# A change to a kernel

A Trainium2 kernel in Tile for eight cores. Each change is traced through the code before it is run; then its result is given, and at the end why.

## The inputs

From the reference program:

~~~python
D_MODEL = 1024
BATCH = 1
SEQ = 1024
DEPTH = 1
CHUNK = 64
Q_BLOCK = 128
N_DIFF_HEADS = 4
DIFF_HEAD_DIM = 64
ATTN_WIDTH = N_DIFF_HEADS * 2 * DIFF_HEAD_DIM
SSM_WIDTH = D_MODEL - ATTN_WIDTH
SSM_GROUP_CH = 16
SSM_GROUPS = SSM_WIDTH // SSM_GROUP_CH
SSM_STATE = 64
MIX_WIDTH = ATTN_WIDTH + SSM_WIDTH
IN_PROJ_WIDTH = 3 * ATTN_WIDTH + SSM_WIDTH
N_EXPERT_GROUPS = 4
EXPERTS_PER_GROUP = 8
N_EXPERTS = N_EXPERT_GROUPS * EXPERTS_PER_GROUP
INNER_TOP_K = 2
D_EXPERT = D_MODEL // 2
MOE_BLOCK = 128
LN_EPS = 1e-5
RMS_EPS = 1e-5
kernel_name = "hymba_style_diffattn_s5_hiermoe_deepnorm"
~~~

The reference program's inputs, by name, type and shape, before any split over the cores:

~~~text
x: bfloat16 [1, 1024, 1024]
w_in: bfloat16 [1, 1024, 2048]
lam_q1: bfloat16 [1, 64]
lam_k1: bfloat16 [1, 64]
lam_q2: bfloat16 [1, 64]
lam_k2: bfloat16 [1, 64]
subln_g: bfloat16 [1, 128]
ssm_a_re: bfloat16 [1, 32, 64]
ssm_a_im: bfloat16 [1, 32, 64]
ssm_log_dt: bfloat16 [1, 32]
ssm_b_re: bfloat16 [1, 32, 64, 16]
ssm_b_im: bfloat16 [1, 32, 64, 16]
ssm_c_re: bfloat16 [1, 32, 16, 64]
ssm_c_im: bfloat16 [1, 32, 16, 64]
ssm_d: bfloat16 [1, 32, 16]
w_glu: bfloat16 [1, 512, 512]
b_glu: bfloat16 [1, 512]
w_out: bfloat16 [1, 1024, 1024]
ln1_g: bfloat16 [1, 1024]
ln1_b: bfloat16 [1, 1024]
w_router_group: bfloat16 [1, 1024, 4]
w_router_expert: bfloat16 [1, 1024, 32]
w_exp_gate: bfloat16 [1, 32, 1024, 512]
w_exp_up: bfloat16 [1, 32, 1024, 512]
w_exp_down: bfloat16 [1, 32, 512, 1024]
ln2_g: bfloat16 [1, 1024]
ln2_b: bfloat16 [1, 1024]
~~~

## The kernel

This version passes the check below. Parts that the changes do not touch are left out, as marked.

~~~python
import math
from contextlib import ExitStack
import concourse.bass as bass
from concourse import masks, mybir
from concourse.kernels.custom_comms.operand import get_peer_info
from concourse.libnrt import PhysicalAddress, logical_to_physical_core_id
BF = mybir.dt.bfloat16
F32 = mybir.dt.float32
U32 = mybir.dt.uint32
AF = mybir.ActivationFunctionType
ALU = mybir.AluOpType
AX = mybir.AxisListType
# ... lines 13 to 18 stand in the diff
I32 = mybir.dt.int32
def input_shard_spec():
    g = (None, C8)
    return {
        "ssm_a_re": g + (None,),
        "ssm_a_im": g + (None,),
        "ssm_log_dt": g,
        "ssm_b_re": g + (None, None),
        "ssm_b_im": g + (None, None),
        "ssm_c_re": g + (None, None),
        "ssm_c_im": g + (None, None),
        "ssm_d": g + (None,),
    }
def kernel(tc, ins, outs):
    nc = tc.nc
    out = outs[0]
    pid = nc.partition_id()
    with ExitStack() as top:
        E = top.enter_context
        E(nc.allow_non_contiguous_dma(reason="small parameter loads"))
        E(nc.allow_low_precision(reason="bf16 operands"))
        const = E(tc.sbuf_pool(name="const", bufs=1))
        wexp = E(tc.sbuf_pool(name="wexp", bufs=1))
        pst = ExitStack()
        psA = pst.enter_context(tc.psum_pool(name="psA", bufs=2))
        psB = pst.enter_context(tc.psum_pool(name="psB", bufs=4))
        def pA():
            return psA.tile([128, 1024], F32, name="pa", tag="pa")
        def pB(shape=(128, 512), dt=F32):
            return psB.tile(list(shape), dt, name="pb", tag="pb")
        V = nc.vector
        G = nc.gpsimd
        S = nc.scalar
        _n = [0]
        pool_ = [None]
        def st(shape, dt=F32):
            _n[0] += 1
            return pool_[0].tile(list(shape), dt, name=f"sp{_n[0]}")
        def tt(o, a, b, op, eng=V):
            eng.tensor_tensor(out=o, in0=a, in1=b, op=op)
        def ts(o, a, s1, op0, s2=None, op1=None, eng=V):
            if op1 is None:
                eng.tensor_scalar(out=o, in0=a, scalar1=s1, scalar2=None, op0=op0)
            else:
                eng.tensor_scalar(out=o, in0=a, scalar1=s1, scalar2=s2, op0=op0, op1=op1)
        wout = const.tile([128, 8, 1024], BF, name="wout")
        wglu = const.tile([128, 4, 512], BF, name="wglu")
        bglu = const.tile([128, 4], BF, name="bglu")
        wrt = const.tile([128, 8, 36], BF, name="wrt")
        subg = const.tile([128, 1], BF, name="subg")
        x_own = const.tile([128, 1024], BF, name="x_own")
# ... lines 70 to 76 stand in the diff
        hd = nc.dram_tensor("hd", [1024, 1024], BF)
        yd = nc.dram_tensor("yd", [1024, 1024], BF)
        early = ExitStack()
        ep = early.enter_context(tc.sbuf_pool(name="early", bufs=1))
        xstk = ExitStack()
        xp = xstk.enter_context(tc.sbuf_pool(name="xp", bufs=1))
        x_sb = [xp.tile([128, 1024], BF, name=f"x{t}") for t in range(8)]
        xv = ins["x"][0].rearrange("(t p) d -> t p d", p=128)
        wqk = ep.tile([128, 8, 128], BF, name="wqk")
        wv = ep.tile([128, 8, 128], BF, name="wv")
        wu = ep.tile([128, 8, 64], BF, name="wu")
        win = ins["w_in"][0].rearrange("(k p) n -> p k n", p=128)
        are = ep.tile([128, 2], BF, name="are")
        aim = ep.tile([128, 2], BF, name="aim")
        ldt = ep.tile([128, 2], BF, name="ldt")
# ... lines 92 to 96 left out
        for g2 in range(2):
            nc.sync.dma_start(out=ldt[64 * g2:64 * g2 + 64, :],
                              in_=ins["ssm_log_dt"][:, g2::2].to_broadcast([64, 2]))
# ... lines 100 to 107 left out
        ident = const.tile([128, 128], BF, name="ident")
        masks.make_identity(nc, ident[:])
        for t in range(1, 8):
            G.dma_start(out=x_sb[t][:], in_=xv[t])
        nc.scalar.dma_start(out=wu[:], in_=win[:, :, bass.ds(pid * 64 + 1536, 64)])
        nc.scalar.dma_start(out=wqk[:, :, 0:64], in_=win[:, :, bass.ds(pid * 64, 64)])
        nc.scalar.dma_start(out=wqk[:, :, 64:128], in_=win[:, :, bass.ds(pid * 64 + 512, 64)])
        nc.sync.dma_start(out=wv[:], in_=win[:, :, bass.ds((pid >> 1) * 128 + 1024, 128)])
        nc.sync.dma_start(out=wglu[:], in_=ins["w_glu"][0].rearrange("(q a) n -> q a n", a=4))
        nc.sync.dma_start(out=bglu[:], in_=ins["b_glu"][0].rearrange("(q a) -> q a", a=4))
        for i, n in enumerate(("lam_q1", "lam_k1", "lam_q2", "lam_k2")):
            nc.sync.dma_start(out=lamv[:, i], in_=ins[n][0:1, :].to_broadcast([128, 64]))
# ... lines 120 to 122 left out
        nc.sync.dma_start(out=x_own[:], in_=ins["x"][0, bass.ds(pid * 128, 128), :])
        nc.sync.dma_start(out=wout[:, 0:4], in_=ins["w_out"][0, 0:512].rearrange("(h d) n -> d h n", d=128))
        nc.sync.dma_start(out=wout[:, 4:8], in_=ins["w_out"][0, 512:1024].rearrange("(q a) n -> q a n", a=4))
        zero = const.tile([128, 256], BF, name="zero")
        nc.vector.memset(zero[:], 0.0)
        hist = []
        def bounded(i_):
# ... lines 130 to 134 left out
            hist.append(i_)
        for e in range(4):
            for dst, nm, kk in ((Gw, "w_exp_gate", 8), (Uw, "w_exp_up", 8), (Dw, "w_exp_down", 4)):
                src = ins[nm][0, bass.ds(pid + 8 * e, 1)].rearrange("o (k p) f -> p (o k) f", p=128)
                for hf in range(2):
                    ks = slice(hf * kk // 2, (hf + 1) * kk // 2)
                    bounded(nc.sync.dma_start(out=dst[:, e, ks], in_=src[:, ks]))
            if e == 1:
                for t in range(8):
                    bounded(nc.sync.dma_start(out=yd[t * 128:t * 128 + 128].rearrange("p (a b) -> p a b", a=4), in_=zero[:].unsqueeze(1).to_broadcast([128, 4, 256])))
            if e == 0:
                for i, n in enumerate(("ln1_g", "ln1_b")):
                    bounded(nc.sync.dma_start(out=lnb[:, i], in_=ins[n][0:1, :].to_broadcast([128, 1024])))
                for i, n in enumerate(("ln2_g", "ln2_b")):
                    for c in range(2):
                        nc.sync.dma_start(out=lnb2[c * 64:c * 64 + 64, i], in_=ins[n][0:1, c * 512:c * 512 + 512].to_broadcast([64, 512]))
        mrow = const.tile([1, 128], BF, name="mrow")
        G.memset(mrow[:, 0:64], 1.0)
        G.memset(mrow[:, 64:128], 0.0)
        mneg = const.tile([1, 128], BF, name="mneg")
        G.memset(mneg[:, 0:64], 0.0)
# ... lines 156 to 161 stand in the diff
        V.tensor_copy(pairm[:, 64:128], pairm[:, 0:64])
        nhalf = const.tile([128, 4], F32, name="nhalf")
        G.memset(nhalf[:], -0.5)
        triu = const.tile([128, 128], BF, name="triu")
        masks.make_upper_triangular(nc, triu[:], 1.0, diag=False)
        ones = const.tile([128, 128], BF, name="ones")
        G.memset(ones[:], 1.0)
        info = const.tile([128, 8, 4, 4], BF, name="info")
        G.iota(info[:, :, :, 0], pattern=[[128, 8], [0, 4]], base=0, channel_multiplier=0,
               allow_small_or_imprecise_dtypes=True)
        G.iota(info[:, :, :, 1], pattern=[[0, 8], [0, 4]], base=0, channel_multiplier=1,
               allow_small_or_imprecise_dtypes=True)
        G.memset(info[:, :, :, 2], 1.0)
        thr = const.tile([128, 4, 7], F32, name="thr")
        G.iota(thr[:], pattern=[[0, 4], [128, 7]], base=128, channel_multiplier=0, allow_small_or_imprecise_dtypes=True)
# ... lines 177 to 179 left out
        G.memset(qT[64:128, :], 0.0)
        G.memset(kT[64:128, :], 0.0)
        G.memset(kT[64:65, :], 1.0)
        vA = ep.tile([128, 8, 129], BF, name="vA")
        G.memset(vA[:, :, 128:129], 1.0)
# ... lines 185 to 187 left out
        m4 = st([64, 4], BF)
        G.memset(m4[:], 1.0)
        G.affine_select(out=m4[:], in_=m4[:], pattern=[[-16, 4]], compare_op=ALU.is_ge, fill=0.0, base=0, channel_multiplier=1)
        G.affine_select(out=m4[:], in_=m4[:], pattern=[[16, 4]], compare_op=ALU.is_ge, fill=0.0, base=15, channel_multiplier=-1)
        ABx = st([128, 2, 2, 9, 64], BF)
        CAx = st([128, 2, 2, 8, 64], BF)
        G.memset(ABx[:], 0.0)
        G.memset(CAx[:], 0.0)
        def xtr(t):
            tp = pB((128, 8, 128), BF)
            for k in range(8):
                nc.tensor.transpose(tp[:, k], x_sb[t][:, k * 128:(k + 1) * 128], ident[:])
            tcs = slice(t * 128, (t + 1) * 128)
            V.tensor_copy(xT[:, 0:4, tcs], tp[:, 0:4])
            S.copy(xT[:, 4:8, tcs], tp[:, 4:8])
        def proj_u(n):
            cs = slice(n * 512, (n + 1) * 512)
            u_ps = pB((64, 512))
            for k in range(8):
                nc.tensor.matmul(u_ps[:], lhsT=wu[:, k], rhs=xT[:, k, cs], start=(k == 0), stop=(k == 7))
            upv = u_ps[:].rearrange("p (c a q) -> p q a c", a=4, q=2)
            S.copy(u2[0:64, :, n * 64:(n + 1) * 64], upv[:, 1])
            V.tensor_copy(u2[64:128, :, n * 64:(n + 1) * 64], upv[:, 0])
        def proj_qk(n):
            cs = slice(n * 512, (n + 1) * 512)
            q_ps = pB()
            for k in range(8):
                nc.tensor.matmul(q_ps[:], lhsT=wqk[:, k], rhs=xT[:, k, cs], start=(k == 0), stop=(k == 7))
            S.copy(qT[0:64, cs], q_ps[0:64])
            S.copy(kT[0:64, cs], q_ps[64:128])
        def proj_v(t4):
# ... lines 219 to 224 left out
            S.copy(vA[:, t4 * 4:t4 * 4 + 4, 0:128], v_ps[:])
        def row_max(qb):
            nk = (qb + 1) * 128
            qs = slice(qb * 128, qb * 128 + 128)
# ... lines 229 to 235 left out
            V.tensor_reduce(out=nma[:, qb:qb + 1], in_=s1[:, 0:nk], axis=AX.X, op=ALU.max, negate=True)
        def max_row(t4):
            rw = pB((1, 512))
            for q4 in range(4):
                nc.tensor.matmul(rw[:, q4 * 128:q4 * 128 + 128], lhsT=nma[:, 4 * t4 + q4:4 * t4 + q4 + 1], rhs=ident[:],
                                 start=True, stop=True)
            S.copy(qT[64:65, t4 * 512:t4 * 512 + 512], rw[:])
        def scores(qb):
            nk = (qb + 1) * 128
            qs = slice(qb * 128, qb * 128 + 128)
# ... lines 246 to 251 left out
            S.activation(PT[:, 0:nk], s2_[:, 0:nk], AF.Exp, scale=0.125)
            return PT
        def values(qb, PT):
# ... lines 255 to 257 left out
            rs = ep2.tile([128, 1], F32, name="rs")
            V.reciprocal(rs[:], ops[:, 128:129])
            S.mul(o_all[:, qb], ops[:, 0:128], rs[:, 0:1])
        ET = mybir.EngineType
        msched = ExitStack()
        msched.enter_context(tc.manual_schedule(engines={ET.PE, ET.DVE, ET.Activation}))
        for t in range(4):
            xtr(t)
        dt_ = st([128, 2])
        S.activation(dt_[:], ldt[:], AF.Exp)
        er = st([128, 2])
        tt(er[:], are[:], dt_[:], ALU.mult)
        ei = st([128, 2])
        tt(ei[:], aim[:], dt_[:], ALU.mult)
        th = st([128, 2])
        S.activation(th[:], er[:], AF.Tanh, scale=0.5)
        mag = st([128, 4])
        S.activation(mag[:, 0:2], er[:], AF.Exp)
        S.activation(mag[:, 2:4], er[:], AF.Exp, scale=8.0)
        tn = st([128, 8])
        ts(tn[:, 0:2], ei[:], 1.0 / TWO_PI, ALU.mult)
        ts(tn[:, 2:4], ei[:], 1.0 / TWO_PI, ALU.mult, 0.25, ALU.add)
        ts(tn[:, 4:6], ei[:], 0.5 / TWO_PI, ALU.mult)
        ts(tn[:, 6:8], ei[:], 8.0 / TWO_PI, ALU.mult)
        tr = st([128, 8])
        ts(tr[:], tn[:], MAGIC, ALU.add, MAGIC, ALU.subtract)
        tf = st([128, 8])
        tt(tf[:], tn[:], tr[:], ALU.subtract)
        ang = ep.tile([128, 2, 2, 128], F32, name="ang")
        for gp in range(2):
            ts(ang[:, 0, gp], iota[:], tf[:, 6 + gp:7 + gp], ALU.mult)
            ts(ang[:, 1, gp], iota[:], tf[:, 6 + gp:7 + gp], ALU.mult, 0.25, ALU.add)
        angr = st([128, 2, 2, 128])
        ts(angr[:], ang[:], MAGIC, ALU.add, MAGIC, ALU.subtract)
        tt(ang[:], ang[:], angr[:], ALU.subtract)
        sc = st([128, 6])
        SINS = TWO_PI * (1.0 - 2.0e-7)
        S.activation(sc[:], tf[:, 0:6], AF.Sin, scale=SINS)
        EsEc = ang
        S.activation(EsEc[:], ang[:], AF.Sin, scale=SINS)
        sin1, cos1, sinh_ = sc[:, 0:2], sc[:, 2:4], sc[:, 4:6]
        pw = st([128, 2, 2, 9])
# ... lines 300 to 303 left out
        om = st([128, 2])
        ts(om[:], th[:], -1.0, ALU.mult, 1.0, ALU.add)
        V.reciprocal(om[:], om[:])
        em1 = st([128, 2])
        tt(em1[:], om[:], th[:], ALU.mult)
        ts(em1[:], em1[:], 2.0, ALU.mult)
        nr = st([128, 2])
        tt(nr[:], em1[:], cos1, ALU.mult)
        s2 = st([128, 2])
        tt(s2[:], sinh_, sinh_, ALU.mult)
        ts(s2[:], s2[:], 2.0, ALU.mult)
        tt(nr[:], nr[:], s2[:], ALU.subtract)
        ni = pw[:, 1, :, 1]
        den = st([128, 2])
        t0 = st([128, 2])
# ... lines 319 to 321 left out
        V.reciprocal(den[:], den[:])
# ... lines 323 to 381 left out
        def expand(X, x0, l0, src, neg_im, eng):
            prr = pw[:, 0, :, l0:l0 + 8].unsqueeze(3).to_broadcast(eshp)
            pri = pw[:, 1, :, l0:l0 + 8].unsqueeze(3).to_broadcast(eshp)
            prc = pwn[:, :, l0:l0 + 8].unsqueeze(3).to_broadcast(eshp) if neg_im else prr
            br_, bi_ = (src[:, ri].unsqueeze(2).to_broadcast(eshp) for ri in range(2))
# ... lines 387 to 391 left out
            for g2 in range(2):
                pr = slice(64 * g2, 64 * g2 + 64)
                for gp in range(2):
                    o = 16 * (2 * gp + g2)
                    for ri, l_, r_, op in ((0, a, b, ALU.subtract), (1, c, d, ALU.subtract if neg_im else ALU.add)):
                        if neg_im:
                            xo = X[pr, ri, gp, x0:x0 + 8].rearrange("p l (c b) -> p l b c", c=4)[:, :, o // 4:o // 4 + 4]
                            l_v, r_v = (v_[pr, gp].rearrange("p l (b c) -> p l b c", c=4) for v_ in (l_, r_))
                        else:
                            xo, l_v, r_v = X[pr, ri, gp, x0:x0 + 8, o:o + 16], l_[pr, gp], r_[pr, gp]
                        tt(xo, l_v, r_v, op, eng)
        expand(ABx, 1, 0, Bb, False, V)
        expand(CAx, 0, 1, Cc, True, G)
        xstk.close()
        sp = early.enter_context(tc.sbuf_pool(name="mid", bufs=1, reuse_waits="tile"))
        pool_[0] = sp
        ep2 = early.enter_context(tc.sbuf_pool(name="mid2", bufs=2, reuse_waits="tile"))
# ... lines 409 to 411 left out
        def pair(X, ri, gp, i):
            return X[:, ri, gp, i:i + 2].rearrange("p l c -> p (l c)")
        WBT = st([128, 2, 2, 4, 128], BF)
        for ri in range(2):
            for gp in range(2):
                wps = pB((128, 4, 128), BF)
                for m in range(4):
                    nc.tensor.transpose(wps[:, m], pair(ABx, ri, gp, 7 - 2 * m), ident[:])
                S.copy(WBT[:, ri, gp], wps[:])
# ... lines 421 to 435 left out
        tt(gin[:, 1], tc2[:], td[:], ALU.subtract)
# ... lines 437 to 440 left out
        gsc = st([128, 2, 2, 128])
        for ri in range(2):
            for gp in range(2):
                V.tensor_tensor_scan(out=gsc[:, ri, gp], data0=mag[:, 2 + gp:3 + gp].to_broadcast([128, 128]),
                                     data1=gin[:, ri, gp], initial=0.0, op0=ALU.mult, op1=ALU.add)
        Hp = st([128, 2, 2, 128], BF)
        G.memset(Hp[:, :, :, 0:1], 0.0)
        tt(ta[:], gsc[:, 0], ec, ALU.mult)
        tt(tb[:], gsc[:, 1], es, ALU.mult)
        tt(Hp[:, 0, :, 1:128], ta[:, :, 0:127], tb[:, :, 0:127], ALU.subtract)
# ... lines 451 to 462 left out
        idsw = st([128, 2, 64], BF)
        S.copy(idsw[:, 0].rearrange("p (c b) -> p c b", c=4), ident[:, 64:128].rearrange("p (b c) -> p c b", c=4))
        S.copy(idsw[:, 1].rearrange("p (c b) -> p c b", c=4), ident[:, 0:64].rearrange("p (b c) -> p c b", c=4))
        KT = st([128, 4, 128], BF)
        S.copy(KT[:, 1:4], kps[:, 1:4].rearrange("p d y c -> p d (y c)"))
        V.scalar_tensor_tensor(out=KT[:, 0], in0=idsw[:].rearrange("p y c -> p (y c)"), scalar=dcol[:, 0:1],
                               in1=kps[:, 0].rearrange("p y c -> p (y c)"), op0=ALU.mult, op1=ALU.add)
        z_r = const.tile([128, 2, 4, 64], BF, name="z_r")
        o_r = const.tile([128, 8, 128], BF, name="o_r")
        with tc.collective(replica_groups=RG, shared_outs=[z_r[:], o_r[:]], sems=2) as cc:
            s1_, s0 = cc.sems
# ... lines 474 to 476 left out
            pts.append(scores(2))
# ... lines 478 to 487 left out
            pts.append(scores(3))
# ... lines 489 to 494 left out
            S.activation(sq[:], yps[:], AF.Square)
            ts(sq[:], sq[:], 0.044715, ALU.mult, 1.0, ALU.add)
            tt(sq[:], sq[:], yps[:], ALU.mult)
            S.activation(sq[:], sq[:], AF.Tanh, scale=math.sqrt(2.0 / math.pi))
            V.scalar_tensor_tensor(out=zv, in0=sq[:], scalar=1.0, in1=yps[:], op0=ALU.add, op1=ALU.mult)
            i1 = cc.remote_dma_broadcast_einops(z_r[:].rearrange("p q c m -> p (q c m)"),
                                                zT[:].rearrange("p s k a -> p (s k a)"), remote_sem=s1_,
                                                rearrange="R (q c b) (S m) -> S (R b) (q c m)",
                                                sizes={"q": 2, "c": 4, "S": 8})
            for qb in range(3, 8):
                if qb < 7:
                    pts.append(scores(qb + 1))
                values(qb, pts[qb])
            lp = const.tile([128, 2, 64], F32, name="lp")
            ls = const.tile([128, 2], F32, name="ls")
            tt(lp[:], lamv[:, 0::2, :], lamv[:, 1::2, :], ALU.mult)
            V.tensor_reduce(out=ls[:], in_=lp[:], axis=AX.X, op=ALU.add)
            le = const.tile([128, 2], F32, name="le")
            S.activation(le[:], ls[:], AF.Exp)
            nlam = const.tile([128, 1], F32, name="nlam")
            tt(nlam[:], le[:, 1:2], le[:, 0:1], ALU.subtract)
            ts(nlam[:], nlam[:], -LAM_INIT, ALU.add)
            sg4 = const.tile([128, 1], F32, name="sg4")
            ts(sg4[:], subg[:], 4.0 * (1.0 - LAM_INIT), ALU.mult)
            hbglu = const.tile([128, 4], F32, name="hbglu")
            ts(hbglu[:], bglu[:], 0.5, ALU.mult)
            i0 = cc.remote_dma_broadcast_einops(o_r[:], o_all[:], remote_sem=s0, rearrange="R p S f -> S p R f")
            cc.wait_inc(s1_, i1, acquire=[z_r[:]])
            cc.wait_inc(s0, i0, acquire=[o_r[:]])
        msched.close()
        zr = z_r[:].rearrange("p q c (k a) -> p c k a q", a=4)
        sT = const.tile([128, 4, 16, 4, 2], BF, name="sT")
        for a2 in range(4):
# ... lines 528 to 530 left out
            t_g = const.tile([128, 16, 4, 2], BF, name=f"t_g{a2 % 2}", tag=f"t_g{a2 % 2}")
            S.activation(t_g[:], gps[:], AF.Tanh, scale=0.25, bias=hbglu[:, a2:a2 + 1])
            V.scalar_tensor_tensor(out=sT[:, a2], in0=t_g[:], scalar=1.0, in1=zr[:, a2], op0=ALU.add, op1=ALU.mult)
        early.close()
        pst.close()
        psL = E(tc.psum_pool(name="psL", bufs=8, reuse_waits="tile"))
        def pL(shape=(128, 512), dt=F32):
            return psL.tile(list(shape), dt, name="pl", tag="pl")
        def warm(n):
            wt = pL()
            for _ in range(n):
                nc.tensor.matmul(wt[:], lhsT=ident[:], rhs=wout[:, 0, 0:512], start=True, stop=True)
        late = ExitStack()
        lt = late.enter_context(tc.sbuf_pool(name="late", bufs=1, reuse_waits="tile"))
# ... lines 545 to 623 stand in the diff
            gpen = lt.tile([128, 4], F32, name="gpen")
            ts(gpen[:], iota[:, 0:4], gif[:, 0:1], ALU.not_equal, -1e30, ALU.mult)
            elm = lt.tile([128, 4, 8], F32, name="elm")
            tt(elm[:], lps[:, 4:36].rearrange("p (g e) -> p g e", g=4), gpen[:].unsqueeze(2).to_broadcast([128, 4, 8]), ALU.add)
# ... lines 628 to 722 stand in the diff
            ye = lt2.tile([128, 1024], BF, name="ye")
            for n in range(2):
                cs = slice(n * 512, n * 512 + 512)
                yp = pL()
                for hb in range(4):
                    nc.tensor.matmul(yp[:], lhsT=hid[:, hb], rhs=wsel(Dw, hb, cs), start=(hb == 0), stop=(hb == 3))
                if n == 0:
                    S.mul(ye[:, cs], yp[:], slc[:, 3:4])
                else:
                    ts(ye[:, cs], yp[:], slc[:, 3:4], ALU.mult)
            G.indirect_dma_start(out=yd[:], out_offset=bass.IndirectOffsetOnAxis(ap=isx[:, 0:1], axis=0), in_=ye[:],
# ... lines 734 to 753 stand in the diff
                rm8 = lt.tile([128, 8], F32, name="rm8")
                V.max(out=rm8[:], in_=rem[:])
                ri8 = lt.tile([128, 8], U32, name="ri8")
                V.max_index(out=ri8[:], in_max=rm8[:], in_values=rem[:])
                rif = lt.tile([128, 1], F32, name="rif")
                V.tensor_copy(rif[:], ri8[:, 0:1])
                rii = lt.tile([128, 1], I32, name="rii")
                V.tensor_copy(rii[:], rif[:])
                sel = lt.tile([128, 4], F32, name="sel")
                ts(sel[:], iota[:, 0:4], rif[:, 0:1], ALU.is_equal)
                step = lt.tile([128, 4], F32, name="step")
                ts(step[:], sel[:], -128.0, ALU.mult)
                tt(pos4[:], pos4[:], step[:].unsqueeze(1).to_broadcast([128, 8, 4]), ALU.add)
                tt(rem[:, 0:4], rem[:, 0:4], step[:], ALU.add)
# ... lines 768 to 774 stand in the diff
                wx = lt.tile([128, 8], F32, name="wx")
                V.tensor_reduce(out=wx[:], in_=wsl[:], axis=AX.X, op=ALU.add)
                infx = lt.tile([128, 8, 4], BF, name="infx")
# ... lines 778 to 785 stand in the diff
                wx_ = lambda W_, k, c: W_[:, bass.ds(ereg, 1), k, c].rearrange("p o f -> p (o f)")
                down(wx_, gate_up(wx_, xe), isx, slc)
# ... lines 788 to 808 stand in the diff
                sp = pL((128, 2))
                nc.tensor.matmul(sp[:], lhsT=pairm[:], rhs=mv[:], start=True, stop=True)
                ms = lt.tile([128, 2], F32, name=f"ms{h}")
                V.tensor_copy(ms[:], sp[:])
                vr = lt.tile([128, 1], F32, name=f"vr{h}")
                V.scalar_tensor_tensor(out=vr[:], in0=ms[:, 0:1], scalar=ms[:, 0:1], in1=ms[:, 1:2], op0=ALU.mult, op1=ALU.subtract)
# ... lines 815 to 840 stand in the diff
~~~

## The check

Each version is built for the chip and then run in the instruction-level simulator with its race detector on. The run must end, and the outputs must be finite and agree with the reference within bounds. A version can fail by a data race, a semaphore race, a deadlock, NaN or inf, wrong values, a read of memory that it has not written, or a refusal by the build. The simulator fills memory that was never written with NaN and refuses most reads of bytes that still belong to an earlier tile. Tile gives a tile its slot at its first write; tiles of one tag take their slots in the order in which the code first writes them, while other ready work may be reordered; a deadlock over slots is found when the kernel is built.

## Change 1, to the kernel above

~~~diff
--- before.py
+++ after.py
@@ -13,6 +13,8 @@
 RG = [list(range(8))]
 C8 = ("core_a", "core_b", "hbm")
 ALPHA = 2.0 ** 0.25
+ALPHA_HI = 1.1875
+ALPHA_LO = ALPHA - ALPHA_HI
 LAM_INIT = 0.8 - 0.6 * math.exp(0.0)
 MAGIC = 12582912.0
 TWO_PI = 2.0 * math.pi
@@ -70,7 +72,6 @@
         lamv = const.tile([128, 4, 64], BF, name="lamv")
         lnb = const.tile([128, 2, 1024], BF, name="lnb")
         lnb2 = const.tile([128, 2, 512], BF, name="lnb2")
-        hres = const.tile([128, 2, 512], BF, name="hres")
         Gw = wexp.tile([128, 4, 8, 512], BF, name="Gw")
         Uw = wexp.tile([128, 4, 8, 512], BF, name="Uw")
         Dw = wexp.tile([128, 4, 4, 1024], BF, name="Dw")
@@ -156,6 +157,14 @@
         G.memset(mneg[:, 64:128], -30000.0)
         iota = const.tile([128, 128], F32, name="iota")
         G.iota(iota[:], pattern=[[1, 128]], base=0, channel_multiplier=0, allow_small_or_imprecise_dtypes=True)
+        ares = const.tile([128, 2, 128], BF, name="ares")
+        rsel = const.tile([128, 2, 2, 192], BF, name="rsel")
+        G.memset(rsel[:], 0.0)
+        for i, c_ in enumerate((ALPHA_HI, ALPHA_LO)):
+            S.mul(ares[:, i], ident[:], 4.0 * c_)
+            S.mul(rsel[:, :, i, 64:128], ident[:].rearrange("p (h m) -> p h m", h=2), c_)
+        iota8 = const.tile([128, 128, 8], BF, name="iota8")
+        G.iota(iota8[:], pattern=[[1, 128], [0, 8]], base=0, channel_multiplier=0, allow_small_or_imprecise_dtypes=True)
         pairm = const.tile([128, 128], F32, name="pairm")
         tt(pairm[:, 0:64], ident[:, 0:64], ident[:, 64:128], ALU.add)
         ts(pairm[:, 0:64], pairm[:, 0:64], 0.5, ALU.mult)
@@ -545,79 +554,88 @@
         hbf = lt.tile([128, 1024], BF, name="hbf")
         stg = ExitStack()
         lt = stg.enter_context(tc.sbuf_pool(name="stg1", bufs=1, reuse_waits="tile"))
+        msched = ExitStack()
+        msched.enter_context(tc.manual_schedule(engines={ET.PE, ET.DVE, ET.Activation}))
+        mix = [pL() for _ in range(2)]
+        for n in range(2):
+            cs = slice(n * 512, n * 512 + 512)
+            for i in range(2):
+                nc.tensor.matmul(mix[n][:], lhsT=ares[:, i], rhs=x_own[:, cs], start=(i == 0), stop=False)
+            for i in range(4, 8):
+                nc.tensor.matmul(mix[n][:], lhsT=sT[:, i - 4].rearrange("p k a q -> p (k a q)"), rhs=wout[:, i, cs],
+                                 start=False, stop=False)
+        warm(4)
         oc = lt.tile([128, 4, 128], F32, name="oc")
         V.scalar_tensor_tensor(out=oc[:], in0=o_r[:, 1::2], scalar=nlam[:, 0:1], in1=o_r[:, 0::2], op0=ALU.mult, op1=ALU.add)
         osq = lt.tile([128, 4, 128], F32, name="osq")
         ssum = lt.tile([128, 4], F32, name="ssum")
-        for hh in range(4):
+        for hh in range(2):
             S.activation(osq[:, hh], oc[:, hh], AF.Square, accum_out=ssum[:, hh:hh + 1])
+        tt(osq[:, 2:4], oc[:, 2:4], oc[:, 2:4], ALU.mult)
+        V.tensor_reduce(out=ssum[:, 2:4], in_=osq[:, 2:4], axis=AX.X, op=ALU.add)
         ts(ssum[:], ssum[:], 1.0 / 128.0, ALU.mult, 1e-5, ALU.add)
         rst = lt.tile([128, 4], F32, name="rst")
         G.tensor_tensor(out=rst[:], in0=ssum[:], in1=nhalf[:], op=ALU.pow)
         an = lt.tile([128, 4, 128], BF, name="an")
-        for hh in range(4):
-            ts(an[:, hh], oc[:, hh], rst[:, hh:hh + 1], ALU.mult)
-        aps = pL((128, 4, 128), BF)
-        for hh in range(4):
-            nc.tensor.transpose(aps[:, hh], an[:, hh], ident[:])
         aT = lt.tile([128, 4, 128], BF, name="aT")
-        ts(aT[:], aps[:], sg4[:, 0:1], ALU.mult)
-        mix = [pL() for _ in range(2)]
-        for n in range(2):
-            for i in range(4, 8):
-                nc.tensor.matmul(mix[n][:], lhsT=sT[:, i - 4].rearrange("p k a q -> p (k a q)"),
-                                 rhs=wout[:, i, n * 512:n * 512 + 512], start=(i == 4), stop=False)
+        ts(an[:, 0], oc[:, 0], rst[:, 0:1], ALU.mult)
+        S.mul(an[:, 2], oc[:, 2], rst[:, 2:3])
+        ts(an[:, 1], oc[:, 1], rst[:, 1:2], ALU.mult)
+        S.mul(an[:, 3], oc[:, 3], rst[:, 3:4])
+        aps = [pL((128, 2, 128), BF) for _ in range(2)]
+        for hh in (0, 2, 1, 3):
+            nc.tensor.transpose(aps[hh // 2][:, hh % 2], an[:, hh], ident[:])
+        ts(aT[:, 0:2], aps[0][:], sg4[:, 0:1], ALU.mult)
+        S.mul(aT[:, 2:4], aps[1][:], sg4[:, 0:1])
         for n in range(2):
             for i in range(4):
                 nc.tensor.matmul(mix[n][:], lhsT=aT[:, i], rhs=wout[:, i, n * 512:n * 512 + 512], start=False, stop=(i == 3))
-        def layernorm(src, base, base_scale, eps, gi, out16, nm_):
-            np_ = len(src)
-            w = 1024 // np_
-            r = lt.tile([128, 1024], F32, name=nm_ + "r")
-            nb_ = lt.tile([128, 1024], BF, name=nm_ + "nb")
-            stt = lt.tile([128, np_, 6], F32, name=nm_ + "st")
-            for n in range(np_):
-                cs = slice(n * w, n * w + w)
-                V.scalar_tensor_tensor(out=r[:, cs], in0=base[:, cs], scalar=base_scale, in1=src[n],
-                                       op0=ALU.mult, op1=ALU.add)
-                V.bn_stats(out=stt[:, n], in_=r[:, cs])
-            mv = lt.tile([128, 2], F32, name=nm_ + "mv")
-            V.bn_aggr(out=mv[:], in_=stt[:].rearrange("p a b -> p (a b)"))
-            rstd = lt.tile([128, 1], F32, name=nm_ + "rs")
-            ts(rstd[:], mv[:, 1:2], eps, ALU.add)
-            G.tensor_tensor(out=rstd[:], in0=rstd[:], in1=nhalf[:, 0:1], op=ALU.pow)
-            for n in range(np_):
-                cs = slice(n * w, n * w + w)
-                ts(nb_[:, cs], r[:, cs], mv[:, 0:1], ALU.subtract, rstd[:, 0:1], ALU.mult)
-                tt(nb_[:, cs], nb_[:, cs], lnb[:, gi, cs], ALU.mult)
-                tt(out16[:, cs], nb_[:, cs], lnb[:, gi + 1, cs], ALU.add)
-        layernorm([m[:] for m in mix], x_own, 4.0 * ALPHA, 16.0e-5, 0, hbf, "l1")
+        stt1 = lt.tile([128, 2, 6], F32, name="stt1")
+        for n in range(2):
+            V.bn_stats(out=stt1[:, n], in_=mix[n][:])
+        mv1 = lt.tile([128, 2], F32, name="mv1")
+        V.bn_aggr(out=mv1[:], in_=stt1[:].rearrange("p a b -> p (a b)"))
+        rs1 = lt.tile([128, 1], F32, name="rs1")
+        ts(rs1[:], mv1[:, 1:2], 16.0e-5, ALU.add)
+        G.tensor_tensor(out=rs1[:], in0=rs1[:], in1=nhalf[:, 0:1], op=ALU.pow)
+        nm1 = lt.tile([128, 1], F32, name="nm1")
+        V.scalar_tensor_tensor(out=nm1[:], in0=mv1[:, 0:1], scalar=-1.0, in1=rs1[:], op0=ALU.mult, op1=ALU.mult)
+        nb1 = lt.tile([128, 2, 512], BF, name="nb1")
+        S.activation(nb1[:, 1], mix[1][:], AF.Identity, scale=rs1[:, 0:1], bias=nm1[:, 0:1])
+        ts(nb1[:, 0], mix[0][:], rs1[:, 0:1], ALU.mult, nm1[:, 0:1], ALU.add)
         Wall = const.tile([128, 8, 32], BF, name="Wall")
         W32 = const.tile([128, 32], BF, name="W32")
-        hps = pL((128, 8, 128), BF)
-        for k in range(8):
-            nc.tensor.transpose(hps[:, k], hbf[:, k * 128:k * 128 + 128], ident[:])
+        hdv = hd[:].rearrange("(r p) f -> p r f", p=128)
         with tc.collective(replica_groups=RG, shared_outs=[hd[:], Wall[:]], sems=2) as cc:
             sh, sw = cc.sems
-            ih = cc.remote_dma_broadcast_einops(hd[:].rearrange("(r p) f -> p r f", p=128), hbf[:], remote_sem=sh,
-                                                repeat="R p f -> S p R f")
             hT = lt.tile([128, 8, 128], BF, name="hT")
-            V.tensor_copy(hT[:, 0:4], hps[:, 0:4])
-            S.copy(hT[:, 4:8], hps[:, 4:8])
+            ih = 0
+            hps = [pL((128, 4, 128), BF) for _ in range(2)]
+            for n in range(2):
+                cs = slice(n * 512, n * 512 + 512)
+                tt(nb1[:, n], nb1[:, n], lnb[:, 0, cs], ALU.mult)
+                tt(hbf[:, cs], nb1[:, n], lnb[:, 1, cs], ALU.add)
+                ih += cc.remote_dma_broadcast_einops(hdv[:, :, cs], hbf[:, cs], remote_sem=sh, repeat="R p f -> S p R f")
+                for k in range(4):
+                    nc.tensor.transpose(hps[n][:, k], hbf[:, n * 512 + k * 128:n * 512 + k * 128 + 128], ident[:])
+                if n == 0:
+                    S.copy(hT[:, 0:4], hps[0][:])
+            V.tensor_copy(hT[:, 4:8], hps[1][:])
             lps = pL((128, 36))
             for k in range(8):
                 nc.tensor.matmul(lps[:], lhsT=hT[:, k], rhs=wrt[:, k], start=(k == 0), stop=(k == 7))
+            warm(10)
             g8 = lt.tile([128, 8], F32, name="g8")
             G.memset(g8[:], -1e30)
             V.tensor_copy(g8[:, 0:4], lps[:, 0:4])
             gm8 = lt.tile([128, 8], F32, name="gm8")
             V.max(out=gm8[:], in_=g8[:])
+            ngm = lt.tile([128, 1], F32, name="ngm")
+            ts(ngm[:], gm8[:, 0:1], -1.0, ALU.mult)
             gi8 = lt.tile([128, 8], U32, name="gi8")
             V.max_index(out=gi8[:], in_max=gm8[:], in_values=g8[:])
             gif = lt.tile([128, 1], F32, name="gif")
             V.tensor_copy(gif[:], gi8[:, 0:1])
-            ngm = lt.tile([128, 1], F32, name="ngm")
-            ts(ngm[:], gm8[:, 0:1], -1.0, ALU.mult)
             gex = lt.tile([128, 4], F32, name="gex")
             gsum = lt.tile([128, 1], F32, name="gsum")
             S.activation(gex[:], g8[:, 0:4], AF.Exp, bias=ngm[:, 0:1], accum_out=gsum[:])
@@ -628,95 +646,82 @@
             em8 = lt.tile([128, 8], F32, name="em8")
             elf = elm[:].rearrange("p g e -> p (g e)")
             V.max(out=em8[:], in_=elf)
+            dm = lt.tile([128, 1], F32, name="dm")
+            tt(dm[:], em8[:, 1:2], em8[:, 0:1], ALU.subtract)
+            de = lt.tile([128, 1], F32, name="de")
+            S.activation(de[:], dm[:], AF.Exp)
             ei8 = lt.tile([128, 8], U32, name="ei8")
             V.max_index(out=ei8[:], in_max=em8[:], in_values=elf)
             eif = lt.tile([128, 2], F32, name="eif")
             V.tensor_copy(eif[:], ei8[:, 0:2])
-            dm = lt.tile([128, 1], F32, name="dm")
-            tt(dm[:], em8[:, 1:2], em8[:, 0:1], ALU.subtract)
-            de = lt.tile([128, 1], F32, name="de")
-            S.activation(de[:], dm[:], AF.Exp)
-            w1 = lt.tile([128, 2], F32, name="w1")
-            V.scalar_tensor_tensor(out=w1[:, 0:1], in0=de[:], scalar=1.0, in1=gsum[:], op0=ALU.add, op1=ALU.mult)
-            V.reciprocal(w1[:, 0:1], w1[:, 0:1])
-            tt(w1[:, 1:2], w1[:, 0:1], de[:], ALU.mult)
+            w1 = lt.tile([128, 1], F32, name="w1")
+            V.scalar_tensor_tensor(out=w1[:], in0=de[:], scalar=1.0, in1=gsum[:], op0=ALU.add, op1=ALU.mult)
+            W32b = lt.tile([128, 32], F32, name="W32b")
+            ts(W32b[:], iota[:, 0:32], eif[:, 1:2], ALU.is_equal, de[:, 0:1], ALU.mult)
+            V.reciprocal(w1[:], w1[:])
             W32a = lt.tile([128, 32], F32, name="W32a")
-            W32b = lt.tile([128, 32], F32, name="W32b")
-            ts(W32a[:], iota[:, 0:32], eif[:, 0:1], ALU.is_equal, w1[:, 0:1], ALU.mult)
-            ts(W32b[:], iota[:, 0:32], eif[:, 1:2], ALU.is_equal, w1[:, 1:2], ALU.mult)
-            tt(W32[:], W32a[:], W32b[:], ALU.add)
+            V.scalar_tensor_tensor(out=W32a[:], in0=iota[:, 0:32], scalar=eif[:, 0:1], in1=W32b[:], op0=ALU.is_equal, op1=ALU.add)
+            ts(W32[:], W32a[:], w1[:, 0:1], ALU.mult)
             iw = cc.remote_dma_broadcast_einops(Wall[:], W32[:], remote_sem=sw, repeat="R p f -> S p R f")
             cc.wait_inc(sw, iw, acquire=[Wall[:]])
             cc.wait_inc(sh, ih, acquire=[hd[:]])
-        stg.close()
-        stg = ExitStack()
-        lt = stg.enter_context(tc.sbuf_pool(name="stg2", bufs=1, reuse_waits="tile"))
         lt2 = stg.enter_context(tc.sbuf_pool(name="stg2b", bufs=2, reuse_waits="tile"))
-        for h in range(2):
-            for c in range(2):
-                nc.sync.dma_start(out=hres[c * 64:c * 64 + 64, h], in_=hbf[h * 64:h * 64 + 64, c * 512:c * 512 + 512])
         w4 = info[:, :, :, 3]
-        V.tensor_copy(w4.unsqueeze(3), Wall[:].rearrange("p t (g c) -> p t g c", c=8)[:, :, :, bass.ds(pid, 1)])
+        wmine = Wall[:].rearrange("p t (g c) -> p t g c", c=8)[:, :, :, bass.ds(pid, 1)].rearrange("p t g o -> p t (g o)")
         m4b = lt.tile([128, 9, 4], BF, name="m4b")
         G.memset(m4b[:, 8], 0.0)
-        ts(m4b[:, 0:8], w4, 0.0, ALU.is_gt)
+        ts(m4b[:, 0:8], wmine, 0.0, ALU.is_gt)
+        V.tensor_copy(w4, wmine)
         pps = pL((128, 9, 4))
         nc.tensor.matmul(pps[:], lhsT=triu[:], rhs=m4b[:], start=True, stop=False)
         for t in range(8):
             nc.tensor.matmul(pps[:, t + 1:9], lhsT=ones[:], rhs=m4b[:, t:t + 1].to_broadcast([128, 8 - t, 4]),
                              start=False, stop=(t == 7))
-        pos4 = lt.tile([128, 8, 4], F32, name="pos4")
         pen = lt.tile([128, 8, 4], F32, name="pen")
         ts(pen[:], m4b[:, 0:8], -4000.0, ALU.mult, 4000.0, ALU.add)
-        tt(pos4[:], pen[:], pps[:, 0:8], ALU.add)
-        rem = lt.tile([128, 8], F32, name="rem")
-        G.memset(rem[:], -4000.0)
-        ts(rem[:, 0:4], pps[:, 8], -128.0, ALU.add)
-        nxm = lt.tile([128, 4, 7], F32, name="nxm")
-        tt(nxm[:], pps[:, 8].unsqueeze(2).to_broadcast([128, 4, 7]), thr[:], ALU.is_gt)
-        nxf = lt.tile([128, 1], F32, name="nxf")
-        V.tensor_reduce(out=nxf[:], in_=nxm[:].rearrange("p a b -> p (a b)"), axis=AX.X, op=ALU.add)
-        nxi = lt.tile([128, 1], I32, name="nxi")
-        V.tensor_copy(nxi[:], nxf[:])
+        posb = lt.tile([128, 4, 8], BF, name="posb")
+        tt(posb[:].rearrange("p e t -> p t e"), pen[:], pps[:, 0:8], ALU.add)
         def slots(posc, infc, Q, s_):
-            for t in range(8):
-                ts(Q[:, t], iota[:], posc(t), ALU.is_equal)
+            tt(Q[:], iota8[:], posc.unsqueeze(1).to_broadcast([128, 128, 8]), ALU.is_equal)
             sl = pL((128, 4))
             for t in range(8):
-                nc.tensor.matmul(sl[:], lhsT=Q[:, t], rhs=infc(t), start=(t == 0), stop=(t == 7))
+                nc.tensor.matmul(sl[:], lhsT=Q[:, :, t], rhs=infc(t), start=(t == 0), stop=(t == 7))
             slc = lt.tile([128, 4], F32, name="slc" + s_)
             V.tensor_copy(slc[:], sl[:])
             ig = lt.tile([128, 1], I32, name="ig" + s_)
             tt(ig[:], slc[:, 0:1], slc[:, 1:2], ALU.add)
+            return ig, slc
+        def scatter_rows(slc, s_):
             iu = lt.tile([128, 1], F32, name="iu" + s_)
             ts(iu[:], slc[:, 2:3], -4096.0, ALU.mult, 4096.0, ALU.add)
             tt(iu[:], iu[:], slc[:, 0:1], ALU.add)
             isx = lt.tile([128, 1], I32, name="isx" + s_)
             tt(isx[:], iu[:], slc[:, 1:2], ALU.add)
-            return ig, isx, slc
+            return isx
         def gather(xg, ig):
             G.indirect_dma_start(out=xg[:], out_offset=None, in_=hd[:], in_offset=bass.IndirectOffsetOnAxis(ap=ig[:, 0:1], axis=0))
         def fetch(xg):
-            xtp = pL((128, 8, 128), BF)
+            xe = lt2.tile([128, 8, 128], BF, name="xe")
+            xtp = [pL((128, 4, 128), BF) for _ in range(2)]
             for k in range(8):
-                nc.tensor.transpose(xtp[:, k], xg[:, k * 128:k * 128 + 128], ident[:])
-            xe = lt2.tile([128, 8, 128], BF, name="xe")
-            V.tensor_copy(xe[:, 0:4], xtp[:, 0:4])
-            S.copy(xe[:, 4:8], xtp[:, 4:8])
+                nc.tensor.transpose(xtp[k // 4][:, k % 4], xg[:, k * 128:k * 128 + 128], ident[:])
+            V.tensor_copy(xe[:, 0:4], xtp[0][:])
+            S.copy(xe[:, 4:8], xtp[1][:])
             return xe
         def gate_up(wsel, xe, between=None):
             gp_ = pL((128, 4, 128))
             up_ = pL((128, 4, 128))
+            sil = lt2.tile([128, 4, 128], F32, name="sil")
+            hid = lt2.tile([128, 4, 128], BF, name="hid")
             for Wt_, pt_ in ((Gw, gp_), (Uw, up_)):
-                if Wt_ is Uw and between:
-                    between()
+                if Wt_ is Uw:
+                    S.activation(sil[:], gp_[:], AF.Silu)
+                    if between:
+                        between()
                 for hb in range(4):
                     for k in range(8):
                         nc.tensor.matmul(pt_[:, hb], lhsT=wsel(Wt_, k, slice(hb * 128, hb * 128 + 128)), rhs=xe[:, k],
                                          start=(k == 0), stop=(k == 7))
-            sil = lt2.tile([128, 4, 128], F32, name="sil")
-            S.activation(sil[:], gp_[:], AF.Silu)
-            hid = lt2.tile([128, 4, 128], BF, name="hid")
             tt(hid[:], sil[:], up_[:], ALU.mult)
             return hid
         def down(wsel, hid, isx, slc):
@@ -734,20 +739,40 @@
                                  in_offset=None, compute_op=ALU.add, bounds_check=1023, oob_is_err=False)
         pre = []
         for e in range(4):
-            Qe = lt.tile([128, 8, 128], BF, name=f"Q{e}")
-            ig, isx, slc = slots(lambda t: pos4[:, t, e:e + 1], lambda t: info[:, t, e], Qe, str(e))
+            Qe = lt.tile([128, 128, 8], BF, name=f"Q{e}")
+            ig, slc = slots(posb[:, e], lambda t: info[:, t, e], Qe, str(e))
             xg = lt.tile([128, 1024], BF, name=f"xg{e}")
             gather(xg, ig)
-            pre.append((xg, isx, slc))
+            pre.append((xg, slc))
+            warm(1)
+        warm(3)
+        isxs = [scatter_rows(pre[e][1], str(e)) for e in range(4)]
+        pos4 = lt.tile([128, 8, 4], F32, name="pos4")
+        tt(pos4[:], pen[:], pps[:, 0:8], ALU.add)
+        rem = lt.tile([128, 8], F32, name="rem")
+        G.memset(rem[:], -4000.0)
+        ts(rem[:, 0:4], pps[:, 8], -128.0, ALU.add)
+        nxm = lt.tile([128, 4, 7], F32, name="nxm")
+        tt(nxm[:], pps[:, 8].unsqueeze(2).to_broadcast([128, 4, 7]), thr[:], ALU.is_gt)
+        nxf = lt.tile([128, 1], F32, name="nxf")
+        V.tensor_reduce(out=nxf[:], in_=nxm[:].rearrange("p a b -> p (a b)"), axis=AX.X, op=ALU.add)
+        nxi = lt.tile([128, 1], I32, name="nxi")
+        V.tensor_copy(nxi[:], nxf[:])
         wsel = [lambda W_, k, c, e=e: W_[:, e, k, c] for e in range(4)]
-        with tc.manual_schedule(engines={ET.PE}):
-            hids, xes = [], [fetch(pre[0][0])]
-            for e in range(4):
-                hids.append(gate_up(wsel[e], xes[e], (lambda e=e: xes.append(fetch(pre[e + 1][0]))) if e < 3 else None))
-                if e >= 1:
-                    down(wsel[e - 1], hids[e - 1], *pre[e - 1][1:])
-            down(wsel[3], hids[3], *pre[3][1:])
-            warm(32)
+        hids, xes = [], [fetch(pre[0][0])]
+        for e in range(4):
+            hids.append(gate_up(wsel[e], xes[e], (lambda e=e: xes.append(fetch(pre[e + 1][0]))) if e < 3 else None))
+            if e >= 1:
+                down(wsel[e - 1], hids[e - 1], isxs[e - 1], pre[e - 1][1])
+        down(wsel[3], hids[3], isxs[3], pre[3][1])
+        mo = [pL() for _ in range(2)]
+        for h in range(2):
+            for i in range(2):
+                for c in range(2):
+                    nc.tensor.matmul(mo[h][:], lhsT=rsel[:, h, i, 64 - 64 * c:192 - 64 * c], rhs=hbf[:, c * 512:c * 512 + 512],
+                                     start=(i == 0 and c == 0), stop=False)
+        warm(24)
+        msched.close()
         nx = nc.values_load(nxi[0:1, 0:1], min_val=0, max_val=28)
         with tc.If(nx > 0):
             with tc.For_i(0, nx, 1):
@@ -768,7 +793,7 @@
                 selb = sel[:].unsqueeze(1).to_broadcast([128, 8, 4])
                 psl = lt.tile([128, 8, 4], F32, name="psl")
                 tt(psl[:], pos4[:], selb, ALU.mult)
-                px = lt.tile([128, 8], F32, name="px")
+                px = lt.tile([128, 8], BF, name="px")
                 V.tensor_reduce(out=px[:], in_=psl[:], axis=AX.X, op=ALU.add)
                 wsl = lt.tile([128, 8, 4], F32, name="wsl")
                 tt(wsl[:], w4, selb, ALU.mult)
@@ -778,8 +803,9 @@
                 V.tensor_copy(infx[:, :, 0:3], info[:, :, 0, 0:3])
                 V.tensor_copy(infx[:, :, 3], wx[:])
                 ereg = nc.values_load(rii[0:1, 0:1], engines=[mybir.EngineType.PE], min_val=0, max_val=3)
-                Qx = lt.tile([128, 8, 128], BF, name="Qx")
-                ig, isx, slc = slots(lambda t: px[:, t:t + 1], lambda t: infx[:, t], Qx, "x")
+                Qx = lt.tile([128, 128, 8], BF, name="Qx")
+                ig, slc = slots(px[:], lambda t: infx[:, t], Qx, "x")
+                isx = scatter_rows(slc, "x")
                 xgx = lt.tile([128, 1024], BF, name="xgx")
                 gather(xgx, ig)
                 xe = fetch(xgx)
@@ -788,21 +814,22 @@
         stg.close()
         stg = ExitStack()
         lt = stg.enter_context(tc.sbuf_pool(name="stg3", bufs=1, reuse_waits="tile"))
-        mm = [lt.tile([128, 512], BF, name=f"mm{h}") for h in range(2)]
+        rr = [lt.tile([128, 8, 512], BF, name=f"rr{h}") for h in range(2)]
         fin = [lt.tile([128, 8, 512], BF, name=f"fin{h}") for h in range(2)]
         ob = [lt.tile([128, 512], BF, name=f"ob{h}") for h in range(2)]
         ydv = yd[:].rearrange("(s h p) f -> h p s f", h=2, p=64)
         outv = out[0].rearrange("(r h p) f -> h p r f", h=2, p=64)
-        with tc.collective(replica_groups=RG, shared_outs=[t_[:] for t_ in mm + fin], shared_ins=[yd[:]], sems=4) as cc:
-            inc = [[cc.remote_dma_broadcast_einops(mm[h][c * 64:c * 64 + 64], ydv[h, :, :, c * 512:c * 512 + 512],
-                                                   remote_sem=cc.sems[h], reduce="R p S f -> S p f", op=ALU.add)
-                    for c in range(2)] for h in range(2)]
+        with tc.collective(replica_groups=RG, shared_outs=[t_[:] for t_ in rr + fin], sems=4) as cc:
+            inc = [sum([cc.remote_dma_broadcast_einops(rr[h][c * 64:c * 64 + 64], ydv[h, :, :, c * 512:c * 512 + 512],
+                                                       remote_sem=cc.sems[h], rearrange="R p S f -> S p R f")
+                        for c in range(2)]) for h in range(2)]
             for h in range(2):
-                cc.wait_inc(cc.sems[h], sum(inc[h]), acquire=[mm[h][:]], acquire_for_writing=[yd[:]] if h else [])
-                r = lt.tile([128, 512], F32, name=f"r{h}")
-                V.scalar_tensor_tensor(out=r[:], in0=hres[:, h], scalar=ALPHA, in1=mm[h][:], op0=ALU.mult, op1=ALU.add)
+                cc.wait_inc(cc.sems[h], inc[h], acquire=[rr[h][:]])
+            for h in range(2):
+                for j in range(8):
+                    nc.tensor.matmul(mo[h][:], lhsT=ident[:], rhs=rr[h][:, j], start=False, stop=(j == 7))
                 stt = lt.tile([128, 6], F32, name=f"stt{h}")
-                V.bn_stats(out=stt[:], in_=r[:])
+                V.bn_stats(out=stt[:], in_=mo[h][:])
                 mv = lt.tile([128, 2], F32, name=f"mv{h}")
                 V.bn_aggr(out=mv[:], in_=stt[:])
                 V.scalar_tensor_tensor(out=mv[:, 1:2], in0=mv[:, 0:1], scalar=mv[:, 0:1], in1=mv[:, 1:2], op0=ALU.mult, op1=ALU.add)
@@ -815,26 +842,22 @@
                 ts(vr[:], vr[:], -1.0, ALU.mult, 1e-5, ALU.add)
                 G.tensor_tensor(out=vr[:], in0=vr[:], in1=nhalf[:, 0:1], op=ALU.pow)
                 nb_ = lt.tile([128, 512], BF, name=f"nb{h}")
-                ts(nb_[:], r[:], ms[:, 0:1], ALU.subtract, vr[:, 0:1], ALU.mult)
+                ts(nb_[:], mo[h][:], ms[:, 0:1], ALU.subtract, vr[:, 0:1], ALU.mult)
                 tt(nb_[:], nb_[:], lnb2[:, 0], ALU.mult)
                 tt(ob[h][:], nb_[:], lnb2[:, 1], ALU.add)
-            for arm in tc.SwitchCoreId([ET.Pool, ET.SP]):
-                me = arm.logical % 8
-                to = PhysicalAddress.from_phys(logical_to_physical_core_id(arm.logical - me, arm.node_id_4), node_id=arm.node_id_4)
-                if me:
-                    peer = get_peer_info(arm.pa, to)
-                    for h in range(2):
+                S.copy(fin[h][:, 0], ob[h][:])
+                for arm in tc.SwitchCoreId([ET.Pool, ET.SP]):
+                    me = arm.logical % 8
+                    to = PhysicalAddress.from_phys(logical_to_physical_core_id(arm.logical - me, arm.node_id_4), node_id=arm.node_id_4)
+                    if me:
+                        peer = get_peer_info(arm.pa, to)
                         cc.remote_dma(fin[h][:, me], ob[h][:], remote_sem=cc.sems[2 + h], pid=peer.peer_pid,
                                       routing_id=peer.peer_routing_id, dma_engine_mask=peer.peer_dma_mask)
-                else:
-                    got = [get_peer_info(PhysicalAddress.from_phys(logical_to_physical_core_id(arm.logical + r, arm.node_id_4),
-                                                                   node_id=arm.node_id_4), to).peer_dma_mask for r in range(1, 8)]
-                    for h in range(2):
-                        for c in range(2):
-                            nc.sync.dma_start(out=outv[h, :, 0, c * 512:c * 512 + 512], in_=ob[h][c * 64:c * 64 + 64])
-                    for h in range(2):
+                    else:
+                        got = [get_peer_info(PhysicalAddress.from_phys(logical_to_physical_core_id(arm.logical + r, arm.node_id_4),
+                                                                       node_id=arm.node_id_4), to).peer_dma_mask for r in range(1, 8)]
                         cc.wait_inc(cc.sems[2 + h], sum(bin(m).count("1") for m in got), acquire=[fin[h][:]])
                         for c in range(2):
-                            nc.sync.dma_start(out=outv[h, :, 1:8, c * 512:c * 512 + 512], in_=fin[h][c * 64:c * 64 + 64, 1:8])
+                            nc.sync.dma_start(out=outv[h, :, :, c * 512:c * 512 + 512], in_=fin[h][c * 64:c * 64 + 64])
         stg.close()
         late.close()
~~~

### Trace

1. Hunks in order.
 - Constants: `ALPHA_HI`, `ALPHA_LO`.
 - `hres` (2048 B) goes. `ares` (512 B), `rsel` (1536 B) and `iota8` (2048 B) arrive in `const`.
 - Stage 1: `mix` gains the residual, work is split over DVE and ACT, layernorm reads PSUM, `hps` becomes two tiles, and the `hd` broadcast is split on `sh`.
 - Router: reordered, W32 recombined.
 - Slots: the positions become bf16 in `posb`, and Q gets the layout [128,128,8]; `scatter_rows` is split off.
 - Experts: `manual_schedule` now covers PE, DVE and ACT; `mo` (2 banks) stays open across the loop.
 - Last stage: `rr` with a plain exchange replaces the reduce into `mm`; column 0 of `fin` is written locally; `SwitchCoreId` sits inside the h loop.

2. Residual constants. 1.1875 is exact in bf16, and so is 4.75. ALPHA_LO is about 0.00171, so its bf16 error is negligible. With start at i=0, `mix[n]` gets x·4·HI, then x·4·LO, four sT terms and four aT terms; stop comes at the last aT. Each n has its own bank, so no `first_mm` clears another group. `ares` and `rsel` are written by `G.memset` and `S.mul` in the prologue, before any read.

3. Does `rsel` reproduce the layout of `hres`? For c=0 the slice is 64:192: output rows 0..63 select hbf rows h*64+m, and rows 64..127 are zero. For c=1 the slice is 0:128: rows 64..127 select hbf rows h*64+m with columns 512..1023. `hres[c*64.., h]` held exactly that. Only (i=0,c=0) has start, and it writes all 128 rows × 512, so the other three accumulate.

4. Attention norm. `ssum[:,0:2]` comes from accumulators and `[:,2:4]` from `tensor_reduce`, so all four are written before `ts(ssum...)`. The transposes go 0,2,1,3 into `aps[0][0]`, `aps[1][0]`, `aps[0][1]`, `aps[1][1]`; both reads follow all four. bf16 pairs are contiguous, so 2-byte transposes land in place.

5. First layernorm. nm1 = -mean·rstd, and both halves compute mix·rstd + nm1. The eps of 16e-5 matches the factor 4. Each instruction has one PSUM tensor input, and Pool touches only SBUF.

6. `sh` receives two broadcasts, with `ih` starting at 0 and summing both. Could one half's increments satisfy the wait early? `cc.wait_inc(sh, ih, acquire=[hd[:]])` waits once, for the total. No intermediate threshold exists. The halves write disjoint columns of `hd`.

7. Router weights: (eq0 + eq1·de)/((1+de)·gsum), the old pair of weights. `w1` is inverted after being formed and before its use.

8. `wmine` merges `(g o)` with strides 8 and 1 and o of size 1. Its value is a [128,8,4] view. A unit trailing dimension leaves stride 8 for the merged one. Whether `rearrange` accepts this on a dynamic slice is not shown by a printed line with the unit dimension trailing; `"p o f -> p (o f)"` shows a leading one. A small residual doubt remains.

9. bf16 positions. Integers 0..127 are exact. Could a rounded larger position alias one? 128 is exact and rounding is monotone, so nothing from 128 to 1023 lands below 128; penalised ones sit near 4000 or above. In the loop, negative integers stay negative. `px` as a bf16 reduce output lies under `nc.allow_low_precision`, and only one of its four terms is nonzero.

10. `Q[:, :, t]` is [128,128] with a step of 8 elements, a legal stationary operand; `Q[p,j,t] = (j == pos[t])`, so `sl[j]` gathers token j as before. `info[...,3]` is copied before the first slots call.

11. Slots of psL (8 banks) under the fixed order. `mix` holds 2; warm, `aps`, `hps` and `lps` retire in turn. At expert 0, `pps` has had its last read (`nxm`). In e=1 the first writes run gp, xtp, xtp, up, then yp, yp; the consumers of the first four precede down's writes in program order. At most about five are live, plus two `mo` from the end. In the loop six remain for sl, xtp×2, gp, up and yp. In no place does a first write need a release that comes later in program order while all slots are full.

12. Two-slot tags. `xe` for e=2 is written within gate_up(1), needing gate_up(0) to be past its reads: it is. hid2 follows down(0). sil2 on ACT needs `hid0`'s multiply, which is earlier on DVE. DVE and ACT orders form no cycle, since every wait points back in the text. Pool is free of the manual order, and its pow ops lie on the same forward path.

13. SBUF. `const` plus `wexp` is about 139 KiB or somewhat more. Merged stg1 with Q, xg, Qx, xgx and 2×7 KiB adds about 45 KiB; the last stage about 37 KiB. Both are well under 208 KiB. The early phase grows by 2 KiB net, and its total cannot be formed from the printed lines.

14. Exchange. `ydv[h]` restricted to c is [64,8,512]; "R p S f -> S p R f" gives [64,8,512] into `rr`, the form used by `o_r`. The removed `shared_ins` and `acquire_for_writing` guarded peers' access to `yd` in the reduce. `yd` is now the source of each core's own send, like unlisted `o_all`. `inc[h]` sums two sends, waited for once per semaphore.

15. `mo` after the loop: eight identity matmuls add `rr[h][:,j]`; stop is at 7 and `bn_stats` follows. The bank was kept by the live tile, and loop matmuls clear only their own banks.

16. `S.copy(fin[h][:, 0], ob[h][:])` writes a shared output before its acquire. Can it race a peer? Peers write `fin[h][:, me]` with me from 1 to 7, so the bytes are disjoint. Could the output DMA read column 0 early? It is a tracked local read of an ACT write, and `acquire=[fin[h][:]]` also follows the copy. How the builder treats a local write to shared bytes before acquire is not visible; no refusal can be derived.

17. On core 0, Pool and SP wait for h=0 before the h=1 pow. Peers send h=0 and then h=1 without needing anything further from core 0, whose `rr` sends were issued before. `sems[2]` and `sems[3]` have one wait each. No cycle arises.

18. Weighing. Arithmetic, PSUM groups and slots all close. The riskiest new access is the local write of `fin` column 0, closed by the disjoint `fin[h][:, me]` with me≥1 and by the read's dependence on the copy. The `(g o)` merge and the unseen early space remain as lesser risks. The forecast is that it passes.

Verdict before the run: it passes the check (chance of passing: 75 in 100).

### Result

The version deadlocked.

~~~text
concourse.bass_interp.DeadlockException: Deadlock detected!
Tile pl_1820 (needed by I-1770, BassTileConditionalBlock from kernel.py::777) is waiting for a slot of tag 'pl' (without tag= or offset=, a tile's tag is its name) of pool 'psL' (bufs=8); only 2 of that tag's slots are held (by pl_1720, pl_1721), but this control-flow block can't start until as many are free as its body uses.
If the tiles on a line above must be live at the same time, raise bufs= for their tag or give some of them another tag.
Core 0, ins I-1941, BassTilePoolBoundary (release boundary of pool stg2b) from kernel.py::814 deadlocked waiting for instruction I-1929, InstMatmult from kernel.py::733 to complete in instruction I-1941
Core 0, ins I-1941, BassTilePoolBoundary (release boundary of pool stg2b) from kernel.py::814 deadlocked waiting for instruction I-1904, InstMatmult from kernel.py::723 to complete in instruction I-1941
Core 0, ins I-1941, BassTilePoolBoundary (release boundary of pool stg2b) from kernel.py::814 deadlocked waiting for instruction I-1879, InstMatmult from kernel.py::723 to complete in instruction I-1941
Core 0, ins I-1941, BassTilePoolBoundary (release boundary of pool stg2b) from kernel.py::814 deadlocked waiting for instruction I-1854, InstTensorCopy from kernel.py::709 to complete in instruction I-1941
Core 0, ins I-1941, BassTilePoolBoundary (release boundary of pool stg2b) from kernel.py::814 deadlocked waiting for instruction I-1930, InstMatmult from kernel.py::733 to complete in instruction I-1941
Core 0, ins I-1941, BassTilePoolBoundary (release boundary of pool stg2b) from kernel.py::814 deadlocked waiting for instruction I-1931, InstActivation from kernel.py::735 to complete in instruction I-1941
Core 0, ins I-1941, BassTilePoolBoundary (release boundary of pool stg
~~~

## Trying a fix

The message says that I-1770, a conditional block, cannot start: `psL` has 8 slots of tag `pl`, `pl_1720` and `pl_1721` hold two, and the block needs as many free as its body uses. The held pair is `mo`, first written before `tc.If` and read only in the last stage. The body takes seven: `sl`, two `xtp`, `gp_`, `up_` and a `yp` for each of two n. Seven plus two is nine. Step 11 counts `yp` once. `mo` before the block set it off, together with the second `xtp`; either alone fits. The I-1941 lines, the last cut off, follow from the block never starting. A repair must free one slot. Moving the first writes of `mo` behind the block frees two and keeps the split `xtp` and the PSUM residual.

~~~diff
--- before.py
+++ after.py
@@ -766,10 +766,4 @@
                 down(wsel[e - 1], hids[e - 1], isxs[e - 1], pre[e - 1][1])
         down(wsel[3], hids[3], isxs[3], pre[3][1])
-        mo = [pL() for _ in range(2)]
-        for h in range(2):
-            for i in range(2):
-                for c in range(2):
-                    nc.tensor.matmul(mo[h][:], lhsT=rsel[:, h, i, 64 - 64 * c:192 - 64 * c], rhs=hbf[:, c * 512:c * 512 + 512],
-                                     start=(i == 0 and c == 0), stop=False)
         warm(24)
         msched.close()
@@ -812,4 +806,10 @@
                 wx_ = lambda W_, k, c: W_[:, bass.ds(ereg, 1), k, c].rearrange("p o f -> p (o f)")
                 down(wx_, gate_up(wx_, xe), isx, slc)
+        mo = [pL() for _ in range(2)]
+        for h in range(2):
+            for i in range(2):
+                for c in range(2):
+                    nc.tensor.matmul(mo[h][:], lhsT=rsel[:, h, i, 64 - 64 * c:192 - 64 * c], rhs=hbf[:, c * 512:c * 512 + 512],
+                                     start=(i == 0 and c == 0), stop=False)
         stg.close()
         stg = ExitStack()
~~~

No `pl` tile is now live across the block, so its seven fit in eight slots. Afterwards `mo` takes two and each `sp` one. `hbf` lies in the pool `late` and `rsel` in `const`, so both outlive `stg.close()`. The moved matmuls leave the manual order, but each writes the tile of the one before, which keeps the start first. The remaining risk is a fault hidden behind the deadlock, most likely in the last exchange or the local write of `fin` column 0. Chance of passing: 80 in 100.

The patched version passed the check.

The run confirms that with `mo` first written behind the block the build no longer deadlocks, and that the version passes the simulator's check; it was not run on a chip. The patch cures the fault. It gives up starting the residual matmuls of `mo` before the loop. That a single `xtp` inside the loop would also fit, with `mo` left early, rests on the count of eight alone; no run tested it.

## Why change 1 failed

The deciding rule comes from the message: a control-flow block "can't start until as many are free as its body uses". The wait is a cycle, because `mo` is released only after `bn_stats` and `ts(nb_[:], mo[h][:]`, which stand behind the block. Before the change no `pl` tile was held across the block, and the old `fetch` with one `xtp` gave a body of six.

On a chip. The build stops while the instructions are being ordered, so no program exists and nothing reaches a chip.

The trace in hindsight. Step 11 went wrong: "In the loop six remain for sl, xtp×2, gp, up and yp." It had the right free count and a wrong body count. Its test, "In no place does a first write need a release that comes later in program order while all slots are full", looks at one first write at a time, as in straight-line code, and does not ask what the block needs before it starts. Comparing the whole body with the slots left beside `mo` was possible from the printed code. Step 18's "slots all close" falls with step 11.

Step 15 is right that the live tile keeps its bank, but "The bank was kept by the live tile" names the very hold that blocks the loop, and the step did not draw that consequence.

Step 17 says Pool and SP wait for h=0. `cc.wait_inc` by default executes nothing. Later accesses to `fin[h]` wait, which here means the output DMAs. Its conclusion is unaffected.

The doubts in steps 8 and 16 concern lines that the patched version still has and with which it passed.

To carry over. When a change keeps a tile of a tag live across a control-flow block of Tile that does not use it, such as an `If` or a loop, add the tiles of that tag that the whole body creates to those held over it, and compare the sum with `bufs`. Do not count on reuse of slots inside the body.
